# A change to a kernel

A Trainium2 kernel in raw Bass. Each change is traced through the code before it is run; then its result is given, and at the end why.

## The inputs

From the reference program:

~~~python
D_MODEL = 2048
BATCH = 1
SEQ = 256
DEPTH = 1
MLA_HEADS = 8
MLA_Q_RANK = 512
MLA_KV_RANK = 512
MLA_NOPE_DIM = 128
MLA_ROPE_DIM = 64
MLA_V_DIM = 128
FOX_HEADS = 8
FOX_HEAD_DIM = 128
D_FF = 5632
CONV_WIDTH = 3
Q_BLOCK = 128
ROPE_THETA = 10000.0
NORM_EPS = 1e-6
IN_SPLITS = (
    MLA_Q_RANK,
    MLA_KV_RANK,
    MLA_ROPE_DIM,
    FOX_HEADS * FOX_HEAD_DIM,
    FOX_HEADS * FOX_HEAD_DIM,
    FOX_HEADS * FOX_HEAD_DIM,
    FOX_HEADS,
    D_MODEL,
    D_MODEL,
)
D_IN = int(sum(IN_SPLITS))
SPLIT_IDX = [int(v) for v in np.cumsum(IN_SPLITS)[:-1]]
kernel_name = "hybrid_mla_fox_convffn_gated_merge"
_drawn_inputs = setup_inputs
def setup_inputs(seed: int = 0) -> dict:
    key = jax.random.key(seed)
    ks = jax.random.split(key, 20)
    def dense(k, shape, fan_in):
        return jax.random.normal(k, shape, jnp.float32) * fan_in ** -0.5
    def gain(k, n):
        return 1.0 + 0.02 * jax.random.normal(k, (DEPTH, n), jnp.float32)
    x = jax.random.normal(ks[0], (BATCH, SEQ, D_MODEL), jnp.float32)
    offset = jax.random.randint(ks[1], (BATCH, 1), 0, 4096)
    positions = (offset + jnp.arange(SEQ)[None, :]).astype(jnp.int32)
    return {
        "x": x,
        "positions": positions,
        "norm_mix": gain(ks[2], D_MODEL),
        "w_in": dense(ks[3], (DEPTH, D_MODEL, D_IN), D_MODEL),
        "b_forget": 3.0 + 0.5 * jax.random.normal(ks[4], (DEPTH, FOX_HEADS), jnp.float32),
        "norm_q_a": gain(ks[5], MLA_Q_RANK),
        "w_uq": dense(ks[6], (DEPTH, MLA_Q_RANK, MLA_HEADS * (MLA_NOPE_DIM + MLA_ROPE_DIM)), MLA_Q_RANK),
        "norm_kv_a": gain(ks[7], MLA_KV_RANK),
        "w_ukv": dense(ks[8], (DEPTH, MLA_KV_RANK, MLA_HEADS * (MLA_NOPE_DIM + MLA_V_DIM)), MLA_KV_RANK),
        "w_proj_mla": dense(ks[9], (DEPTH, MLA_HEADS * MLA_V_DIM, D_MODEL), MLA_HEADS * MLA_V_DIM),
        "w_proj_fox": dense(ks[10], (DEPTH, FOX_HEADS * FOX_HEAD_DIM, D_MODEL), FOX_HEADS * FOX_HEAD_DIM),
        "w_out": dense(ks[11], (DEPTH, D_MODEL, D_MODEL), D_MODEL),
        "norm_ffn": gain(ks[12], D_MODEL),
        "w_ffn_in": dense(ks[13], (DEPTH, D_MODEL, 2 * D_FF), D_MODEL),
        "w_conv": dense(ks[14], (DEPTH, CONV_WIDTH, 2 * D_FF), CONV_WIDTH),
        "b_conv": 0.02 * jax.random.normal(ks[15], (DEPTH, 2 * D_FF), jnp.float32),
        "w_ffn_out": dense(ks[16], (DEPTH, D_FF, D_MODEL), D_FF),
        "norm_final": 1.0 + 0.02 * jax.random.normal(ks[17], (D_MODEL,), jnp.float32),
    }
def setup_inputs(seed=0):
    import zlib
    import numpy as np
    out = dict(_drawn_inputs(seed))
    spreads = {}
    factors = {'norm_mix': 7.502,
     'norm_q_a': 8.0,
     'norm_kv_a': 8.0,
     'norm_ffn': 3.93,
     'b_conv': 3.925,
     'norm_final': 2.826}
    for name, (base, spread) in spreads.items():
        noise = np.random.default_rng([zlib.crc32(name.encode()), seed]).standard_normal(out[name].shape)
        drawn = base * np.exp(spread * noise) if base else spread * noise
        out[name] = __import__('jax').numpy.asarray(drawn.astype(out[name].dtype))
    for name, factor in factors.items():
        out[name] = (out[name] * factor).astype(out[name].dtype)
    return out
~~~

## The kernel

This version passes the check below. Parts that the changes do not touch are left out, as marked.

~~~python
import math
from contextlib import ExitStack
import numpy as np
import concourse.bass as bass
from concourse import mybir
from concourse.alu_op_type import AluOpType as ALU
P = 128
S = 256
D = 2048
NB = S // P
KD = D // P
RANK = 512
KR = RANK // P
H = 8
HD = 128
ROPE = 64
HALF = ROPE // 2
FF = 5632
KF = FF // P
# ... lines 20 to 32 left out
PIECE = CHUNK // 2
SCORES = 3 * P
KIB = 1024
class Phase:
    def __init__(self, before, trips, widths, dmas=None):
# ... lines 38 to 71 left out
MERGE = Phase(LAST, 4, [PIECE] * 4)
OUT = Phase(MERGE, 2, [PIECE] * 8)
FFN_IN = Phase(OUT, FF // 512, [PIECE] * 8, [2] * 8)
FFN_OUT = Phase(FFN_IN, 2, [PIECE] * 22)
READ_A = {MERGE: 1}
READ_B = {MERGE: 1 + H}
# ... lines 78 to 83 stand in the diff
class Chain:
    def __init__(self, engine, sem):
        self.engine, self.sem, self.base, self.i, self.n, self.per_body = engine, sem, 0, 0, 0, 0
    def body(self, i, per_body, base=None):
# ... lines 88 to 90 left out
    def done(self, instruction):
        self.n += 1
        instruction.then_inc(self.sem, 1)
    def wait(self, back=0):
# ... lines 95 to 98 left out
def hybrid_layer(nc, x, positions, norm_mix, w_in, b_forget, norm_q_a, w_uq, norm_kv_a, w_ukv, w_proj_mla,
# ... lines 100 to 103 left out
    with ctx:
# ... lines 105 to 107 left out
        XT_AT = SPLIT_AT + 32 * KIB
        BIG_AT = XT_AT + 32 * KIB
# ... lines 110 to 114 left out
        def keep(name, shape, dtype=F32):
            t = at(name, shape, small[0], dtype)
            small[0] += -(-4 * int(np.prod(shape[1:])) // 32) * 32
            return t
# ... lines 119 to 123 left out
        gain_final = at("gain_final", [P, D], XT_AT)
        y_out = at("y_out", [P, NB, D], XT_AT + 8 * KIB)
        squares_y = at("squares_y", [P, 2, NB, 512], XT_AT + 24 * KIB)
# ... lines 127 to 140 left out
        def staged(name, shape, dtype=F32):
            t = at(name, shape, stage[0], dtype)
            stage[0] += -(-4 * int(np.prod(shape[1:])) // 32) * 32
            return t
        fqk_hi, fqk_lo = (staged(f"fqk_{n}", [P, 2, S], F32R) for n in ("hi", "lo"))
# ... lines 146 to 156 stand in the diff
        cum_q = staged("cum_q", [P, NB, H])
        cum_now = staged("cum_now", [P, NB])
        top, den, rden = (staged(n, [P, 2, NB]) for n in ("top", "den", "rden"))
        assert stage[0] <= BIG_AT + 87 * KIB, stage[0] - BIG_AT - 87 * KIB
        ones = at("ones", [P, P], BIG_AT + 87 * KIB)
        ident = at("ident", [P, P], BIG_AT + 87 * KIB + 512)
        oT_split = [[at(f"oT_{n}_{m}", [P, H, S], BIG_AT + place * KIB, F32R) for m, place in halves]
                    for n, halves in (("fox", (("hi", 48), ("lo", 56))), ("mla", (("hi", 32), ("lo", 40))))]
# ... lines 165 to 172 left out
        def early_at(name, shape, dtype=F32):
            t = at(name, shape, early[0], dtype)
            early[0] += -(-4 * int(np.prod(shape[1:])) // 32) * 32
            return t
        upto = early_at("upto", [P, S])
        inv_freq = early_at("inv_freq", [P, HALF])
        pos_i = early_at("pos_i", [P, NB], I32)
        pos = early_at("pos", [P, NB])
# ... lines 181 to 187 stand in the diff
        nlf_wide = early_at("nlf_wide", [P, 2, NB, P])
        assert early[0] <= SMALL_AT
# ... lines 190 to 196 stand in the diff
        rstd_wide = keep("rstd_wide", [P, S])
        q_rot_all = at("q_rot_all", [P, NB, H, ROPE], small[0])
        hidden = keep("hidden", [P, 2, 2, S])
        assert small[0] <= nc.sbuf_usable_end, small[0] - nc.sbuf_usable_end
        bank = ctx.enter_context(nc.psum_tensor("bank", [P, 8, 512], F32))
        th = bank[:, 4, :].rearrange("p (t s) -> p t s", s=S)
        def sem(name):
            return ctx.enter_context(nc.semaphore(name))
# ... lines 205 to 208 left out
        pair_read = sems("pair_a_read", "pair_b_read")
# ... lines 210 to 216 left out
        angles_ready, tables_ready, f_abs, f_exp, misc_read, krot_ready, kr_turned, kr_hi_ready, kr_ready = sems(
# ... lines 218 to 221 left out
        class Norm:
            def __init__(self, n):
                self.squared, self.varied, self.rooted, self.scaled, self.turned, self.hi, self.lo = sems(
                    *(f"{n}_{m}" for m in ("squared", "varied", "rooted", "scaled", "turned", "hi", "lo")))
        norm_x, norm_h, norm_cq, norm_ckv, norm_y = (Norm(n) for n in ("x", "h", "cq", "ckv", "y"))
        fox_hi, fox_lo, mla_hi, mla_lo, qrope_ready, qrot_ready, v_turned, bank5_hi, bank7_hi, bank5_lo, bank7_lo = \
            sems("fox_hi", "fox_lo", "mla_hi", "mla_lo", "qrope_ready", "qrot_ready", "v_turned", "bank5_hi",
# ... lines 229 to 239 left out
        last_product, last_added = sems("last_product", "last_added")
        y_ready = sems("y_ready_block_0", "y_ready_block_1_left", "y_ready_block_1_right")
        block = ctx.enter_context(nc.Block())
# ... lines 243 to 247 left out
        def _(sp):
            def load(phase, i, c, *parts):
# ... lines 250 to 253 left out
                wide = len(parts) * n
                rows = raw[slot][:, 0:k * wide].rearrange("p (k n) -> p k n", k=k)
                for t, part in enumerate(parts):
                    sp.dma_start(rows[:, :, t * n:(t + 1) * n], part).then_inc(raw_landed[slot], 16)
            def load_proj(phase, i, c0, j):
                if phase is PROJ0:
                    slot, of_heads = phase.slot(0), w_uq_v.rearrange("p k (h n) -> p k h n", h=H)
                    sp.wait_ge(lo_done, phase.freed(0, 0))
                    for k in range(KR):
                        sp.dma_start(raw[slot][:, k * H * ROPE:(k + 1) * H * ROPE].rearrange("p (h n) -> p h n", h=H),
                                     of_heads[:, k, :, HD:HD + ROPE]).then_inc(raw_landed[slot], 16)
# ... lines 265 to 275 left out
            for quarter in range(4):
                cols = slice(quarter * 512, quarter * 512 + 512)
                sp.dma_start(x_in[:, :, cols], x_blocks[:, :, cols]).then_inc(x_landed[quarter], 16)
# ... lines 279 to 300 left out
            for at0, col, n in ((0, COL_KROPE, ROPE), (ROPE, COL_F, H)):
                sp.dma_start(misc[:, :, at0:at0 + n], w_in_v[:, :, col:col + n]).then_inc(
# ... lines 303 to 338 left out
            for half in range(2):
                cols = slice(half * (D // 2), (half + 1) * (D // 2))
# ... lines 341 to 343 left out
        def rotary_sums(engine, out, b, heads):
            of_cos, of_sin = (t[:, b, 0:heads * ROPE].rearrange("p (h n) -> p h n", n=ROPE) for t in (rot_a, rot_b))
            engine.tensor_tensor(out[:, :, 0:HALF], of_cos[:, :, 0:HALF], of_sin[:, :, HALF:ROPE], ALU.subtract)
            return engine.tensor_tensor(out[:, :, HALF:ROPE], of_cos[:, :, HALF:ROPE], of_sin[:, :, 0:HALF], ALU.add)
        @block.gpsimd
        def _(pool):
            nc.gpsimd.memset(ident[:, :], 0.0).then_inc(pool_chain, 1)
# ... lines 351 to 371 left out
            for b in range(NB):
                pool.wait_ge(q_products, b + 1)
                rotary_sums(nc.gpsimd, q_rot_all[:, b, :, :], b, H).then_inc(qrope_ready, 1)
# ... lines 375 to 383 left out
        def _(act):
            def split_hi(phase, i, p):
# ... lines 386 to 392 left out
                nc.scalar.activation(w_hi[s][:, 0:n], raw[phase.slot(c)][:, p % 2 * n:p % 2 * n + n],
                                     ACT.Copy).then_inc(hi_done, 1)
            def turned_hi(norm, source, gain, out, tiles, at_once=False):
                for k in tiles:
                    act.wait_ge(norm.turned, KR if at_once else k + 1)
                    nc.scalar.activation(out(k), source(k), ACT.Copy,
                                         scale=gain_T[:, gain + k:gain + k + 1]).then_inc(norm.hi, 1)
            def take_root(norm, blocks=slice(0, NB), n=1):
                act.wait_ge(norm.varied, n)
                nc.scalar.activation(root[:, blocks], var[:, blocks], ACT.Sqrt).then_inc(norm.rooted, 1)
# ... lines 403 to 406 left out
            def spread_rstd(b, n):
                act.wait_ge(wide_rstd, n)
                nc.scalar.activation(rstd_wide[:, :], bank[:, b, 0:S], ACT.Copy).then_inc(spread_ready, 1)
            def latent_squares(norm, first, done):
                act.wait_ge(piece_used, done)
                for b in range(NB):
                    nc.scalar.activation(junk[:, b * RANK:(b + 1) * RANK], bank[:, first + b, :], ACT.Square,
                                         accum_out=ss[:, b, 0:1]).then_inc(norm.squared, 1)
# ... lines 415 to 418 left out
            for p in range(10):
# ... lines 420 to 426 left out
                if p >= 8:
                    b = p - 8
                    if b:
                        act.wait_ge(norm_x.squared, b)
                    nc.scalar.activation(junk[:, :], x_in[:, b, :], ACT.Square,
                                         accum_out=ss[:, b, 0:1]).then_inc(norm_x.squared, 1)
# ... lines 433 to 440 left out
            nc.scalar.activation(misc_T[:, :], bank[0:MISC, 4, 0:S], ACT.Copy).then_inc(misc_copied, 1)
# ... lines 442 to 448 left out
            nc.scalar.activation(zln[:, :, :], zexp[:, :, :], ACT.Ln, bias=1.0).then_inc(f_exp, 1)
            for p in range(16, 18):
                split_hi(LATENT, 0, p)
# ... lines 452 to 458 stand in the diff
            for p in range(4, 8):
                split_hi(PROJ0, 0, p)
            take_root(norm_ckv)
# ... lines 462 to 467 left out
            def stage_fox_hi(n):
                act.wait_ge(fox_by_token, n)
                nc.scalar.activation(fqk_hi[:, :, :].rearrange("p a b -> p (a b)"), bank[:, 4, :], ACT.Copy)
                nc.scalar.activation(vT[0][:, :], bank[:, 5, 0:S], ACT.Copy).then_inc(fox_hi, 1)
# ... lines 472 to 477 left out
            def one_head(phase, i, n, first):
# ... lines 479 to 483 left out
                act.wait_ge(piece_used, phase.piece(i, first - 1))
                nc.scalar.activation(mqk_hi[:, :, :].rearrange("p a b -> p (a b)"), bank[:, 6, :], ACT.Copy)
                nc.scalar.activation(vT[1][:, :], bank[:, 7, 0:S], ACT.Copy).then_inc(mla_hi, 1)
# ... lines 487 to 493 stand in the diff
                                     ACT.Copy).then_inc(bank7_hi, 1)
                if phase is LAST:
                    act.wait_ge(o_read[1], H - 1)
# ... lines 497 to 506 left out
                for branch in range(2):
                    act.wait_ge(p_turned[branch], n)
                    nc.scalar.activation(pT_hi[branch][:, :], bank[:, 5 + 2 * branch, 0:SCORES],
                                         ACT.Copy).then_inc(p_hi[branch], 1)
# ... lines 511 to 515 left out
                last.then_inc(pair_read[1], 1)
# ... lines 517 to 519 left out
            def output_hi(branch, heads):
                nc.scalar.activation(oT_split[branch][0][:, heads, :], oT[:, branch, heads, :],
                                     ACT.Copy).then_inc(o_split_hi, 1)
# ... lines 523 to 530 left out
            def merged_hi(n):
                act.wait_ge(merged, n)
                panel = bass.ds((n - 1) * 4, 4)
                nc.scalar.activation(mT_hi[:, panel, :], gates[:, bass.ds((n - 1) * 4 + KD, 4), :], ACT.Copy, scale=0.5).then_inc(m_hi, 1)
# ... lines 535 to 541 left out
            def residual_squares(norm, pair, read, panel):
                squares = squares_h if norm is norm_h else squares_y
                act.wait_ge(pair_read[pair], read)
                for b in range(NB):
                    last = nc.scalar.activation(squares[:, pair, b, :],
                                                h[:, b, panel * 512:panel * 512 + 512], ACT.Square,
                                                accum_out=ss[:, b, panel:panel + 1])
                last.then_inc(norm.squared, 1)
            def turned_panel_hi(n):
# ... lines 551 to 555 left out
                last.then_inc(norm_h.hi, 1)
# ... lines 557 to 580 left out
            def hidden_panel(i, b, n, between):
# ... lines 582 to 590 left out
                act.wait_ge(pair_read[b], i + (READ_A, READ_B)[b][FFN_IN] + 1)
# ... lines 592 to 609 left out
            for i in range(FFN_OUT.trips):
                for p in range(4):
                    split_hi(FFN_OUT, i, p)
                if i == 0:
                    hidden_panel(FFN_IN.trips - 1, 1, 2 * FFN_IN.trips, lambda step: split_hi(FFN_OUT, 0, 4 + step))
                else:
                    residual_squares(norm_y, 1, READ_B[FFN_OUT] + i, 2 * i - 1)
                    split_hi(FFN_OUT, i, 4)
                    split_hi(FFN_OUT, i, 5)
                for p in range(6, 44):
                    split_hi(FFN_OUT, i, p)
# ... lines 621 to 631 stand in the diff
        @block.vector
        def _(dve):
            chain = Chain(dve, dve_chain)
            def split_lo(phase, i, p):
                c, n, s = p // 2, phase.widths[p // 2], phase.split_slot(p)
                dve.wait_ge(hi_done, phase.piece(i, p))
                nc.vector.tensor_tensor(w_lo[s][:, 0:n], raw[phase.slot(c)][:, p % 2 * n:p % 2 * n + n],
                                        w_hi[s][:, 0:n].bitcast(F32), ALU.subtract).then_inc(lo_done, 1)
            def reciprocal_root(norm, squares, panels, width, out=rstd, ready=None, within=None, blocks=slice(0, NB),
                                n=1):
                dve.wait_ge(norm.squared, squares)
                source, sums, mean, rooted, out = ss[:, blocks, 0], newt[:, blocks], var[:, blocks], root[:, blocks], \
                    out[:, blocks]
                if panels > 1:
                    chain.link(nc.vector.reduce_sum(sums, ss[:, blocks, 0:panels], AX.X))
                    source = sums
                if within is not None:
                    for _ in range(2):
                        chain.link(nc.vector.tensor_tensor(sums, source, within[:, blocks], ALU.mult))
                        source = sums
                nc.vector.tensor_scalar(mean, source, 1.0 / width, EPS, ALU.mult, ALU.add).then_inc(norm.varied, 1)
                dve.wait_ge(norm.rooted, n)
                chain.link(nc.vector.reciprocal(out, rooted))
                chain.link(nc.vector.scalar_tensor_tensor(out=sums, in0=out, scalar=-0.5, in1=out, op0=ALU.mult,
                                                          op1=ALU.mult))
                chain.link(nc.vector.tensor_tensor(sums, sums, mean, ALU.mult))
                last = nc.vector.scalar_tensor_tensor(out=out, in0=sums, scalar=1.5, in1=out, op0=ALU.add, op1=ALU.mult)
                if within is not None:
                    chain.link(last)
                    last = nc.vector.tensor_tensor(out, out, within[:, blocks], ALU.mult)
                if ready is None:
                    chain.link(last)
                else:
                    last.then_inc(ready, 1)
                    dve.wait_ge(ready, 1)
# ... lines 667 to 670 left out
            def by_token(tiles, count, ready):
                nc.vector.tensor_tensor(tiles, tiles, rstd_wide[:, :].unsqueeze(1).to_broadcast([P, count, S]),
                                        ALU.mult).then_inc(ready, 1)
            def turned_lo(norm, source, gain, hi, lo, tiles, at_once=False):
                for k in tiles:
                    dve.wait_ge(norm.hi, KR if at_once else k + 1)
                    nc.vector.scalar_tensor_tensor(out=lo(k), in0=source(k), scalar=gain_T[:, gain + k:gain + k + 1],
                                                   in1=hi(k).bitcast(F32), op0=ALU.mult,
                                                   op1=ALU.subtract).then_inc(norm.lo, 1)
# ... lines 680 to 711 left out
            for bits in (5, 13, 21, None):
                part = rest if bits is None else math.floor(rest * 2.0 ** bits) / 2.0 ** bits
# ... lines 714 to 724 left out
            for p in range(2, 10):
# ... lines 726 to 728 left out
                if p == 7:
                    dve.wait_ge(taps_turned, 1)
                    nc.vector.tensor_copy(conv_T[:, :, :, :].rearrange("p a h t -> p (a h t)"), bank[:, 1, 0:8 * KF])
                    nc.vector.tensor_copy(gain_T[:, KD:2 * KD + 2 * KR],
                                          bank[:, 1, 8 * KF:8 * KF + KD + 2 * KR]).then_inc(taps_read, 1)
# ... lines 734 to 740 left out
            last.then_inc(pair_read[1], 1)
# ... lines 742 to 750 left out
            for b in range(NB):
                last = nc.vector.scalar_tensor_tensor(out=zf[:, b, :], in0=misc_of(b, slice(ROPE, MISC)),
                                                      scalar=rstd_x[:, b:b + 1], in1=bf[:, :], op0=ALU.mult, op1=ALU.add)
            chain.link(last)
            nc.vector.scalar_tensor_tensor(out=zabs[:, :, :], in0=zf[:, :, :], scalar=-1.0, in1=zf[:, :, :],
                                           op0=ALU.mult, op1=ALU.max).then_inc(f_abs, 1)
            nc.vector.tensor_scalar(nlf[:, :, :], zf[:, :, :], -1.0, 0.0, ALU.mult, ALU.max)
            for b in range(NB):
                last = rotary_products(b, misc_of(b, slice(0, ROPE)), 1, rstd_x)
# ... lines 760 to 766 stand in the diff
            dve.wait_ge(f_exp, 2)
            nc.vector.tensor_tensor(nlf[:, :, :], nlf[:, :, :], zln[:, :, :], ALU.add).then_inc(nlf_ready, 1)
# ... lines 769 to 775 stand in the diff
            nc.vector.tensor_scalar(cum_q[:, :, :].rearrange("p b h -> p (b h)"), bank[:, 7, 0:NB * H], -1.0, None,
                                    ALU.mult).then_inc(cumq_read, 1)
            for p in range(3, 5):
                split_lo(PROJ0, 0, p)
            for head in range(H):
# ... lines 781 to 783 left out
                if head == 2:
# ... lines 785 to 788 left out
                    last.then_inc(pair_read[0], 1)
# ... lines 790 to 804 left out
            def shift(branch, n, scale, bias):
# ... lines 806 to 811 left out
                nc.vector.tensor_scalar(top[:, branch, :], top[:, branch, :], -1.0, None,
                                        ALU.mult).then_inc(shifted[branch], 1)
            def normalise(branch, n):
                dve.wait_ge(expd[branch], n)
                chain.link(nc.vector.reciprocal(rden[:, branch, :], den[:, branch, :]))
                for b, cols in enumerate((slice(0, P), slice(P, SCORES))):
                    last = nc.vector.tensor_scalar(prob[branch][:, cols], prob[branch][:, cols],
                                                   rden[:, branch, b:b + 1], None, ALU.mult)
                last.then_inc(normed[branch], 1)
            def one_head(phase, i, n, first):
                chain.body(n - 1, HEAD_STEPS, before_heads)
                dve.wait_ge(piece_used, phase.piece(i, first - 5))
                by_token(tiles_of(4, 3), 3, fox_by_token)
                for p in range(2):
                    split_lo(phase, i, first + p)
# ... lines 827 to 834 stand in the diff
                        out=prob[0][:, cols], in0=decay[:, bass.ds(n - 1, 1), 0:P * (b + 1)],
                        scalar=cum_now[:, b:b + 1], in1=mask[:, cols], op0=ALU.add, op1=ALU.add)
                chain.done(last)
                dve.wait_ge(mla_hi, n)
                lo_of(mqk_hi, mqk_lo, bank[:, 6, :]).then_inc(mla_lo, 1)
# ... lines 840 to 846 stand in the diff
                chain.wait()
                shift(0, n, FOX_SCALE, prob[0])
                split_lo(phase, i, first + 6)
# ... lines 850 to 860 left out
                for branch in range(2):
                    dve.wait_ge(p_hi[branch], n)
                    nc.vector.tensor_tensor(pT_lo[branch][:, :], bank[:, 5 + 2 * branch, 0:SCORES],
                                            pT_hi[branch][:, :].bitcast(F32), ALU.subtract).then_inc(p_lo[branch], 1)
# ... lines 865 to 874 left out
            def output_lo(branch, heads, done):
                dve.wait_ge(o_split_hi, done)
                nc.vector.tensor_tensor(oT_split[branch][1][:, heads, :], oT[:, branch, heads, :],
                                        oT_split[branch][0][:, heads, :].bitcast(F32), ALU.subtract).then_inc(o_split, 1)
# ... lines 879 to 888 left out
            def weigh(pair, first, n, done):
                dve.wait_ge(piece_used, done)
# ... lines 891 to 894 left out
                last.then_inc(pair_read[pair], 1)
            def merge_panel(n, done, between):
                weigh(1, KD, n, done)
                dve.wait_ge(pair_read[1], READ_B[MERGE] + n)
                nc.vector.tensor_tensor(gates[panel_of(n, KD)], gates[panel_of(n, 0)], gates[panel_of(n, KD)],
                                        ALU.add).then_inc(merged, 1)
                between()
                dve.wait_ge(m_hi, n)
                nc.vector.scalar_tensor_tensor(out=mT_lo[panel_of(n, 0)], in0=gates[panel_of(n, KD)], scalar=0.5,
                                               in1=mT_hi[panel_of(n, 0)].bitcast(F32), op0=ALU.mult,
                                               op1=ALU.subtract).then_inc(m_lo, 1)
# ... lines 906 to 915 left out
            def add_residual(pair, done, source, panel):
                dve.wait_ge(piece_used, done)
                cols = slice(panel * 512, panel * 512 + 512)
                for b in range(NB):
                    last = nc.vector.tensor_tensor(h[:, b, cols], bank[:, 2 * pair + b, :], source[:, b, cols], ALU.add)
                last.then_inc(pair_read[pair], 1)
            def turned_panel_lo(n):
                dve.wait_ge(norm_h.hi, n + 1)
# ... lines 924 to 928 left out
                last.then_inc(norm_h.lo, 1)
# ... lines 930 to 956 left out
            def hidden_panel(i, b, n, between):
                chain.body(n - 1, PANEL_STEPS, before_ffn)
                nc.vector.tensor_copy(conv_now[:, b, :, :, :],
                                      conv_T[:, :, :, bass.ds((n - 1) * 2, 2)]).then_inc(taps_on, 1)
                dve.wait_ge(piece_used, FFN_IN.piece(i, 8 * b + 7))
                by_token(tiles_of(2 * b, 4), 4, hidden_by_token)
                for part in range(2):
                    dve.wait_ge(first_tap, (n - 1) * 2 + (part + 1))
# ... lines 965 to 972 left out
                last.then_inc(pair_read[b], 1)
# ... lines 974 to 977 left out
                nc.vector.tensor_tensor(hidden[:, 0, :, :], hidden[:, 0, :, :], hidden[:, 1, :, :],
                                        ALU.mult).then_inc(act_ready, 1)
# ... lines 980 to 982 left out
                nc.vector.scalar_tensor_tensor(out=aT_lo[:, tiles, :], in0=hidden[:, 0, :, :], scalar=0.5,
                                               in1=aT_hi[:, tiles, :].bitcast(F32), op0=ALU.mult,
                                               op1=ALU.subtract).then_inc(a_lo, 1)
# ... lines 986 to 993 left out
                hidden_panel(i, 0, i * 2 + 1, lambda step: split_lo(FFN_IN, i, 12 + step))
                split_lo(FFN_IN, i, 14)
                split_lo(FFN_IN, i, 15)
# ... lines 997 to 1011 stand in the diff
                if i == 0:
                    hidden_panel(FFN_IN.trips - 1, 1, 2 * FFN_IN.trips, lambda step: split_lo(FFN_OUT, 0, 4 + step))
                    chain.body(0, 0, before_ffn + 2 * FFN_IN.trips * PANEL_STEPS)
                else:
                    add_residual(1, FFN_OUT.piece(i - 1, 43), h, 2 * i - 1)
                    split_lo(FFN_OUT, i, 4)
                    split_lo(FFN_OUT, i, 5)
                    dve.wait_ge(gain_landed, 16)
                    gain_panel(0)
                for p in range(6, 44):
                    split_lo(FFN_OUT, i, p)
                    if i and p == 8:
                        gain_panel(1)
                    if p == 25:
# ... lines 1026 to 1042 stand in the diff
                return nc.tensor.matmul(out, still, moving, start=start, stop=stop, skip_group_check=True)
            def product(out, still, moving, start, stop):
                mm(out, still[0], moving[0], start, False)
                mm(out, still[0], moving[1], False, False)
                return mm(out, still[1], moving[0], False, stop)
            def weights(phase, p, col, n):
                s = phase.split_slot(p)
                return w_hi[s][:, col:col + n], w_lo[s][:, col:col + n]
# ... lines 1051 to 1062 left out
            def moving_tiles(phase, p, k0, wide, outs, xk, k_last):
                def run():
                    for kk in range(2):
                        k = k0 + kk
                        for b in range(NB):
                            hi, lo = xk(k)
# ... lines 1069 to 1074 left out
            def turn(norm, source, target, tiles):
                for k in tiles:
                    if k >= 4:
                        pe.wait_ge(norm.lo, k - 3)
# ... lines 1079 to 1084 left out
            nc.tensor.transpose(bank[:, 1, 0:KD], mix_rows[:, :], ident[0:KD, 0:KD]).then_inc(mix_turned, 1)
# ... lines 1086 to 1089 left out
            for p in range(8):
                pe.wait_ge(norm_x.lo, 2 * p + 2)
# ... lines 1092 to 1094 left out
                if p == 4:
# ... lines 1096 to 1101 left out
                    nc.tensor.transpose(bank[:, 1, 8 * KF:8 * KF + n_rows], gain_rows[:, :],
                                        ident[0:n_rows, 0:n_rows]).then_inc(taps_turned, 1)
# ... lines 1104 to 1120 left out
            for p in range(10, 18):
                piece(LATENT, 0, p, moving_tiles(LATENT, p, 2 * (p - 10), RANK, lambda b: bank[:, b, :], xk, KD - 1))
                if p == 12:
                    pe.wait_ge(misc_copied, 1)
                    pe.wait_ge(spread_ready, 1)
                    for b in range(NB):
                        last = nc.tensor.transpose(bank[:, 5, b * MISC:(b + 1) * MISC], misc_T[:, b * P:(b + 1) * P],
                                                   ident[0:MISC, 0:MISC])
                    last.then_inc(misc_turned, 1)
                    pe.wait_ge(pair_read[1], 1)
                    turn(norm_cq, cq_n, latent_bank(6), range(KR))
                if p == 15:
# ... lines 1133 to 1139 stand in the diff
                    nc.tensor.matmul(bank[:, 7, 0:H], upto[:, 0:P], nlf[:, 0, :], start=True, stop=True)
                    nc.tensor.matmul(bank[:, 7, H:2 * H], upto[:, P:S], nlf[:, 0, :], start=True, stop=False)
                    nc.tensor.matmul(bank[:, 7, H:2 * H], upto[:, 0:P], nlf[:, 1, :], start=False,
# ... lines 1143 to 1169 left out
            def decay_of(head):
# ... lines 1171 to 1176 left out
                wide = nlf_wide[:, head % 2]
# ... lines 1178 to 1180 left out
                if head == 5:
                    pe.wait_ge(pair_read[0], 1)
# ... lines 1183 to 1189 left out
            pe.wait_ge(norm_ckv.lo, KR)
            pe.wait_ge(decay_read, H)
            project_mla(PROJ0, 0, 10)
            def scores(branch, n, qk_hi, qk_lo, rotary, q_at=0):
                for b in range(NB):
                    out = bank[:, 4 + 2 * branch, b * P:b * P + (b + 1) * P]
                    qs, ks = slice(b * P, (b + 1) * P), slice(0, (b + 1) * P)
# ... lines 1197 to 1203 stand in the diff
                for blk in range(3):
                    last = nc.tensor.transpose(bank[:, 5 + 2 * branch, blk * P:(blk + 1) * P],
                                               prob[branch][:, blk * P:(blk + 1) * P], ident[:, :])
# ... lines 1207 to 1213 left out
            def one_head(phase, i, n, first):
                pe.wait_ge(pair_read[1], n)
                for p in range(8):
                    piece(phase, i, first + p, still_tiles(phase, first + p, 2 * p, 4, 4 * P,
                                                   lambda t: bank[:, 2 + t // 2, t % 2 * S:t % 2 * S + S], xk, KD - 1))
                    if p == 1:
                        pe.wait_ge(qrot_ready, n)
                        pe.wait_ge(mla_hi, n)
                        pe.wait_ge(fox_lo, n)
                        scores(0, n, fqk_hi, fqk_lo, False)
                        for b in range(NB):
# ... lines 1225 to 1232 stand in the diff
                        pe.wait_ge(bank5_lo, n)
                        scores(1, n, mqk_hi, mqk_lo, True, q_at=1)
                    if p == 5:
# ... lines 1236 to 1253 left out
            with pe.Fori(0, MERGE.trips) as i:
                for p in range(8):
                    pair, q = p // 4, p % 4
                    if q == 0:
                        pe.wait_ge(pair_read[pair], i + (READ_A, READ_B)[pair][MERGE])
# ... lines 1259 to 1262 left out
            def moving_panels(phase, i, per_panel, activation, ready, k_last, after=lambda i, p: None, pieces=None):
                for p in range(pieces or 2 * per_panel):
                    pair, q = p // per_panel, p % per_panel
                    if q == 0:
                        pe.wait_ge(pair_read[pair], i + (READ_A, READ_B)[pair][phase])
                    pe.wait_ge(*ready(q))
# ... lines 1269 to 1271 left out
            def turn_residual(n):
                pe.wait_ge(pair_read[n % 2], (READ_A, READ_B)[n % 2][OUT] + n // 2 + 1)
                if n >= 2:
                    pe.wait_ge(norm_h.lo, n - 1)
# ... lines 1276 to 1289 left out
            def ffn_in_body(i, first):
                for p in range(16):
                    pair, q = p // 8, p % 8
                    if q == 0:
                        pe.wait_ge(pair_read[pair], i + (READ_A, READ_B)[pair][FFN_IN])
                    if first:
                        pe.wait_ge(norm_h.lo, q // 2 + 1)
# ... lines 1297 to 1299 left out
                    if first and p == 2:
                        pe.wait_ge(norm_h.lo, 3)
# ... lines 1302 to 1304 left out
                ffn_in_body(i, False)
            def hidden_tile(k):
                return aT_hi[:, k, :], aT_lo[:, k, :]
# ... lines 1308 to 1321 stand in the diff
def kernel(**inputs):
    import concourse.bacc as bacc
    from concourse.bass_utils import run_bass_kernel_spmd
# ... lines 1325 to 1334 left out
~~~

## The check

Each version is built for the chip and then run in the instruction-level simulator with its race detector on. The run must end, and the outputs must be finite and agree with the reference within bounds. A version can fail by a data race, a semaphore race, a deadlock, NaN or inf, wrong values, a read of memory that it has not written, or a refusal by the build. The simulator fills memory that was never written with NaN and refuses most reads of bytes that still belong to an earlier tile.

## Change 1, to the kernel above

~~~diff
--- before.py
+++ after.py
@@ -78,6 +78,7 @@
 for _phase, _before in ((OUT, MERGE), (FFN_IN, OUT), (FFN_OUT, FFN_IN)):
     READ_A[_phase] = READ_A[_before] + _before.trips
     READ_B[_phase] = READ_B[_before] + _before.trips
+LAST_PARTS = ((0, D - 512, D), (1, D - 512, D - 256), (1, D - 256, D))
 O_GROUPS = ((1, slice(0, 4)), (1, slice(4, H - 1)), (1, slice(H - 1, H)), (0, slice(0, 4)), (0, slice(4, H)))
 GROUPS_READ = (1, 1, 2, 3, 4, 4, 5, 5)
 TILES_AT = {1: (4, 6), 3: (6, 8), 6: (8, 10), 7: (10, 12), 8: (12, 14), 9: (14, 16)}
@@ -146,11 +147,11 @@
         fv_hi, fv_lo = (staged(f"fv_{n}", [P, NB, HD], F32R) for n in ("hi", "lo"))
         mqk_hi, mqk_lo = (staged(f"mqk_{n}", [P, 2, S], F32R) for n in ("hi", "lo"))
         mv_hi, mv_lo = (staged(f"mv_{n}", [P, NB, HD], F32R) for n in ("hi", "lo"))
-        qr_hi, qr_lo = (staged(f"qr_{n}", [ROPE, S], F32R) for n in ("hi", "lo"))
-        kr_hi, kr_lo = (staged(f"kr_{n}", [ROPE, S], F32R) for n in ("hi", "lo"))
+        qr_parts, kr_hi = (staged(n, [2 * ROPE, S], F32R) for n in ("qr_parts", "kr_hi"))
+        kr_lo = staged("kr_lo", [ROPE, S], F32R)
         prob = [staged(f"prob_{n}", [P, SCORES]) for n in ("fox", "mla")]
         pT_hi, pT_lo = ([staged(f"pT_{n}_{m}", [P, SCORES], F32R) for n in ("fox", "mla")] for m in ("hi", "lo"))
-        q_rot = staged("q_rot", [P, NB, ROPE])
+        q_rot = staged("q_rot", [P, NB, 2, ROPE])
         vT = [staged(f"vT_{n}", [P, S]) for n in ("fox", "mla")]
         mask = staged("mask", [P, SCORES])
         decay = staged("decay", [P, H, S])
@@ -181,7 +182,7 @@
         ang, turns, redu = (early_at(n, [P, 2, NB, HALF]) for n in ("ang", "turns", "redu"))
         bf = early_at("bf", [P, H])
         zf, zabs, zexp, zln, nlf = (early_at(n, [P, NB, H]) for n in ("zf", "zabs", "zexp", "zln", "nlf"))
-        k_rot = early_at("k_rot", [P, NB, ROPE])
+        k_rot = early_at("k_rot", [P, NB, 2, ROPE])
         cos_t, sin_t = (early_at(n, [P, NB, HALF]) for n in ("cos_t", "sin_t"))
         misc_T = early_at("misc_T", [MISC, S])
         rot_a, rot_b = (early_at(f"rot_{n}", [P, NB, H * ROPE]) for n in ("a", "b"))
@@ -190,7 +191,7 @@
         gain_T = keep("gain_T", [P, 2 * KD + 2 * KR])
         conv_T = keep("conv_T", [P, 4, 2, KF])
         conv_now = keep("conv_now", [P, 2, 4, 2, 2])
-        ss = keep("ss", [P, NB, 4])
+        ss = keep("ss", [P, NB, 5])
         var, root, rstd, newt = (keep(n, [P, NB]) for n in ("var", "root", "rstd", "newt"))
         rstd_x = keep("rstd_x", [P, NB])
         spare = keep("spare", [P, 4])
@@ -452,7 +453,7 @@
             for p in range(2):
                 split_hi(PROJ0, 0, p)
             act.wait_ge(kr_turned, 1)
-            nc.scalar.activation(kr_hi[:, :], bank[0:ROPE, 6, 0:S], ACT.Copy).then_inc(kr_hi_ready, 1)
+            nc.scalar.activation(kr_hi[:, :], bank[:, 6, 0:S], ACT.Copy).then_inc(kr_hi_ready, 1)
             for p in range(2, 4):
                 split_hi(PROJ0, 0, p)
             latent_squares(norm_ckv, 0, LATENT.piece(0, 17))
@@ -487,7 +488,7 @@
                 split_hi(phase, i, first + 4)
                 split_hi(phase, i, first + 5)
                 act.wait_ge(v_turned, n)
-                nc.scalar.activation(qr_hi[:, :], bank[0:ROPE, 5, S:2 * S], ACT.Copy)
+                nc.scalar.activation(qr_parts[:, :], bank[:, 5, S:2 * S], ACT.Copy)
                 nc.scalar.activation(fv_hi[:, :, :].rearrange("p a b -> p (a b)"), bank[:, 5, 0:S],
                                      ACT.Copy).then_inc(bank5_hi, 1)
                 nc.scalar.activation(mv_hi[:, :, :].rearrange("p a b -> p (a b)"), bank[:, 7, 0:S],
@@ -621,11 +622,12 @@
                     if p == 25:
                         residual_squares(norm_y, 0, READ_A[FFN_OUT] + i + 1, 2 * i)
             nc.scalar.activation(spare[:, 3:4], rstd_x[:, 0:1], ACT.Sqrt)
-            for b in range(NB):
-                act.wait_ge(last_added, b + 1)
-                nc.scalar.activation(squares_y[:, 1, b, :], h[:, b, D - 512:D], ACT.Square,
-                                     accum_out=ss[:, b, 3:4]).then_inc(norm_y.squared, 1)
-                take_root(norm_y, slice(b, b + 1), b + 1)
+            for n, (b, left, right) in enumerate(LAST_PARTS):
+                act.wait_ge(last_added, n + 1)
+                nc.scalar.activation(squares_y[:, 1, b, left % 512:left % 512 + right - left], h[:, b, left:right],
+                                     ACT.Square, accum_out=ss[:, b, 3 + n // 2:4 + n // 2]).then_inc(norm_y.squared, 1)
+                if right == D:
+                    take_root(norm_y, slice(b, b + 1), b + 1)
             act.wait_ge(norm_y.scaled, 1)
             nc.scalar.activation(y_out[:, 1, D // 2:D], y_out[:, 1, D // 2:D], ACT.Copy,
                                  scale=rstd[:, 1:2]).then_inc(y_ready[2], 1)
@@ -760,7 +762,8 @@
             last.then_inc(misc_read, 1)
             dve.wait_ge(misc_read, 1)
             for b in range(NB):
-                last = rotary_sums(nc.vector, k_rot[:, b:b + 1, :], b, 1)
+                for copy in range(2):
+                    last = rotary_sums(nc.vector, k_rot[:, b, copy:copy + 1, :], b, 1)
             last.then_inc(krot_ready, 1)
             split_lo(LATENT, 0, 16)
             split_lo(LATENT, 0, 17)
@@ -769,7 +772,7 @@
             for p in range(2):
                 split_lo(PROJ0, 0, p)
             dve.wait_ge(kr_hi_ready, 1)
-            nc.vector.tensor_tensor(kr_lo[:, :], bank[0:ROPE, 6, 0:S], kr_hi[:, :].bitcast(F32),
+            nc.vector.tensor_tensor(kr_lo[:, :], bank[0:ROPE, 6, 0:S], kr_hi[0:ROPE, :].bitcast(F32),
                                     ALU.subtract).then_inc(kr_ready, 1)
             split_lo(PROJ0, 0, 2)
             dve.wait_ge(cumq_done, 1)
@@ -827,8 +830,10 @@
                 stage_fox_lo(n)
                 for p in range(2, 4):
                     split_lo(phase, i, first + p)
-                nc.vector.tensor_copy(q_rot[:, :, :], q_rot_all[:, :, bass.ds(n - 1, 1), :].rearrange(
-                    "p b h n -> p b (h n)")).then_inc(qrot_ready, 1)
+                for copy in range(2):
+                    last = nc.vector.tensor_copy(q_rot[:, :, copy, :], q_rot_all[:, :, bass.ds(n - 1, 1), :].rearrange(
+                        "p b h n -> p b (h n)"))
+                last.then_inc(qrot_ready, 1)
                 chain.link(nc.vector.tensor_copy(cum_now[:, :], cum_q[:, :, bass.ds(n - 1, 1)]))
                 for b, cols in enumerate((slice(0, P), slice(P, SCORES))):
                     last = nc.vector.scalar_tensor_tensor(
@@ -840,7 +845,8 @@
                 split_lo(phase, i, first + 4)
                 split_lo(phase, i, first + 5)
                 dve.wait_ge(bank5_hi, n)
-                nc.vector.tensor_tensor(qr_lo[:, :], bank[0:ROPE, 5, S:2 * S], qr_hi[:, :].bitcast(F32), ALU.subtract)
+                lower = qr_parts[ROPE:2 * ROPE, :]
+                nc.vector.tensor_tensor(lower, bank[ROPE:2 * ROPE, 5, S:2 * S], lower.bitcast(F32), ALU.subtract)
                 lo_of(fv_hi, fv_lo, bank[:, 5, 0:S]).then_inc(bank5_lo, 1)
                 dve.wait_ge(bank7_hi, n)
                 lo_of(mv_hi, mv_lo, bank[:, 7, 0:S]).then_inc(bank7_lo, 1)
@@ -997,15 +1003,13 @@
             ffn_in_body(0, True)
             with dve.Fori(1, FFN_IN.trips) as i:
                 ffn_in_body(i, False)
-            def gain_panel(panel, blocks=range(NB)):
-                if len(blocks) == NB:
-                    dve.wait_ge(pair_read[panel % 2], (READ_A, READ_B)[panel % 2][FFN_OUT] + panel // 2 + 1)
-                else:
-                    dve.wait_ge(last_added, blocks[0] + 1)
-                cols = slice(panel * 512, panel * 512 + 512)
-                for b in blocks:
-                    last = nc.vector.tensor_tensor(y_out[:, b, cols], h[:, b, cols], gain_final[:, cols], ALU.mult)
-                return last
+            def gain_part(b, left, right):
+                return nc.vector.tensor_tensor(y_out[:, b, left:right], h[:, b, left:right], gain_final[:, left:right],
+                                               ALU.mult)
+            def gain_panel(panel):
+                dve.wait_ge(pair_read[panel % 2], (READ_A, READ_B)[panel % 2][FFN_OUT] + panel // 2 + 1)
+                for b in range(NB):
+                    gain_part(b, panel * 512, panel * 512 + 512)
             for i in range(FFN_OUT.trips):
                 for p in range(4):
                     split_lo(FFN_OUT, i, p)
@@ -1026,17 +1030,18 @@
                         add_residual(0, FFN_OUT.piece(i, 21), h, 2 * i)
                     if i and p == 27:
                         gain_panel(2)
-            for b in range(NB):
+            for n, (b, left, right) in enumerate(LAST_PARTS):
                 block = slice(b, b + 1)
-                dve.wait_ge(last_product, b + 1)
-                nc.vector.tensor_tensor(h[:, b, D - 512:D], bank[:, 2 + b, :], h[:, b, D - 512:D],
-                                        ALU.add).then_inc(last_added, 1)
-                gained = gain_panel(3, range(b, b + 1))
-                chain.done(gained)
-                reciprocal_root(norm_y, 4 + b, 4, D, ready=norm_y.scaled if b else None, blocks=block, n=b + 1)
-                cols = slice(0, D // 2 if b else D)
-                nc.vector.tensor_scalar(y_out[:, b, cols], y_out[:, b, cols], rstd[:, block], None,
-                                        ALU.mult).then_inc(y_ready[b], 1)
+                dve.wait_ge(last_product, n + 1)
+                nc.vector.tensor_tensor(h[:, b, left:right], bank[:, 2 + b, left % 512:left % 512 + right - left],
+                                        h[:, b, left:right], ALU.add).then_inc(last_added, 1)
+                dve.wait_ge(last_added, n + 1)
+                chain.done(gain_part(b, left, right))
+                if right == D:
+                    reciprocal_root(norm_y, 4 + n, 4 + b, D, ready=norm_y.scaled if b else None, blocks=block, n=b + 1)
+                    cols = slice(0, D // 2 if b else D)
+                    nc.vector.tensor_scalar(y_out[:, b, cols], y_out[:, b, cols], rstd[:, block], None,
+                                            ALU.mult).then_inc(y_ready[b], 1)
         @block.tensor
         def _(pe):
             def mm(out, still, moving, start, stop):
@@ -1133,7 +1138,8 @@
                     pe.wait_ge(norm_cq.lo, KR)
                     pe.wait_ge(krot_ready, 1)
                     for b in range(NB):
-                        last = nc.tensor.transpose(bank[0:ROPE, 6, b * P:(b + 1) * P], k_rot[:, b, :], ident[:, :])
+                        last = nc.tensor.transpose(bank[:, 6, b * P:(b + 1) * P],
+                                                   k_rot[:, b, :, :].rearrange("p t n -> p (t n)"), ident[:, :])
                     last.then_inc(kr_turned, 1)
                 if p == 16:
                     pe.wait_ge(nlf_ready, 1)
@@ -1197,7 +1203,8 @@
                     last = product(out, (qk_hi[:, q_at, qs], qk_lo[:, q_at, qs]),
                                    (qk_hi[:, 1 - q_at, ks], qk_lo[:, 1 - q_at, ks]), True, not rotary)
                     if rotary:
-                        last = product(out, (qr_hi[:, qs], qr_lo[:, qs]), (kr_hi[:, ks], kr_lo[:, ks]), False, True)
+                        mm(out, qr_parts[:, qs], kr_hi[:, ks], False, False)
+                        last = mm(out, qr_parts[0:ROPE, qs], kr_lo[:, ks], False, True)
                 last.then_inc(scores_done[branch], 1)
             def turn_probabilities(branch, n):
                 pe.wait_ge(normed[branch], n)
@@ -1225,8 +1232,8 @@
                             cols = slice(b * P, (b + 1) * P)
                             nc.tensor.transpose(bank[:, 5, cols], vT[0][:, cols], ident[:, :])
                             nc.tensor.transpose(bank[:, 7, cols], vT[1][:, cols], ident[:, :])
-                            last = nc.tensor.transpose(bank[0:ROPE, 5, S + b * P:S + (b + 1) * P], q_rot[:, b, :],
-                                                       ident[:, :])
+                            last = nc.tensor.transpose(bank[:, 5, S + b * P:S + (b + 1) * P],
+                                                       q_rot[:, b, :, :].rearrange("p t n -> p (t n)"), ident[:, :])
                         last.then_inc(v_turned, 1)
                     if p == 3:
                         pe.wait_ge(mla_lo, n)
@@ -1308,14 +1315,15 @@
             for i in range(FFN_OUT.trips):
                 moving_panels(FFN_OUT, i, 22, hidden_tile, lambda q: (a_lo, q + 1), KF - 1,
                               pieces=2 * 22 - SPLIT_SLOTS * (i == FFN_OUT.trips - 1))
-            for b in range(NB):
+            for n, (b, left, right) in enumerate(LAST_PARTS):
                 tokens = slice(b * P, (b + 1) * P)
+                col, wide = left % 512, right - left
                 for k in range(KF - 2 * SPLIT_SLOTS, KF):
                     p, kk = 22 + k // 2, k % 2
-                    if b == 0 and kk == 0:
+                    if n == 0 and kk == 0:
                         pe.wait_ge(lo_done, FFN_OUT.piece(FFN_OUT.trips - 1, p))
-                    last = product(bank[:, 2 + b, :], [part[:, tokens] for part in hidden_tile(k)],
-                                   weights(FFN_OUT, p, kk * 512, 512), False, k == KF - 1)
+                    last = product(bank[:, 2 + b, col:col + wide], [part[:, tokens] for part in hidden_tile(k)],
+                                   weights(FFN_OUT, p, kk * 512 + col, wide), False, k == KF - 1)
                 last.then_inc(last_product, 1)
 NAMES = ["x", "positions", "norm_mix", "w_in", "b_forget", "norm_q_a", "w_uq", "norm_kv_a", "w_ukv", "w_proj_mla",
          "w_proj_fox", "w_out", "norm_ffn", "w_ffn_in", "w_conv", "b_conv", "w_ffn_out", "norm_final"]
~~~

### Trace

1. Hunks in the diff's order.
 - `LAST_PARTS` is new: (0,1536,2048), (1,1536,1792), (1,1792,2048).
 - Staged buffers: `qr_parts` and `kr_hi` become [128,256], `kr_lo` stays [64,256], `qr_hi`/`qr_lo` go, and `q_rot` doubles.
 - `k_rot` doubles, and `ss` goes from 4 to 5 columns.
 - ACT: `kr_hi` and `qr_parts` copy all 128 partitions of banks 6 and 5. The tail loop has three parts.
 - DVE: two copies go into `k_rot` and `q_rot`, `kr_lo` reads `kr_hi[0:ROPE]`, and the low half of q is formed in place in `qr_parts[64:128]`. `gain_panel` is split up and the tail has three parts.
 - PE: the k and q rotary transposes write 128 partitions, rotary scores take two matmuls, and the last products are cut into three parts.

2. Space. Old rotary buffers: 4 × 1024 = 4096 bytes; new: 3 × 1024 = 3072. `q_rot` goes from 512 to 1024. The staged total falls by 512, so its assert holds. `k_rot` adds 512 to the early area, and `ss` goes from 32 to 64 bytes (40 padded). Those starting addresses are left out, so neither sum can be formed; the growth is small.

3. Does the shift bring a staged buffer under a later overlay? The printed staged sizes come to about 37 KiB and must end by 87 KiB, so staging starts at or below about 50 KiB. It can overlap `oT_fox_lo` at 56 to 64 KiB. `prob_fox` moves down 1024 bytes and may enter that range. Fox `output_lo` for the last heads needs their fox outputs, which follow the transposes that read `prob[0]`. That dependency covers this move. The staging start itself is left out.

4. k path. `k_rot[:, b, copy:copy+1, :]` is [128,1,64], which `rotary_sums` splits at 32. Four calls run, and `krot_ready` sits on the last; VectorE's queue is strict FIFO. PE waits `krot_ready` and `norm_cq.lo` ≥ KR, then transposes [128,128] with the full `ident`. Rows 64 to 127 of bank 6 were cq tiles whose low parts have already been taken. ACT waits `kr_turned`; DVE waits `kr_hi_ready` before reading bank 6 and `kr_hi[0:64]`. Shapes agree at [64,256].

5. q path, first head. Both `tensor_copy` calls write disjoint 64-wide slices, and `qrot_ready` is on the second. The transposes write bank 5 columns 256:512 on all partitions. ACT waits `v_turned` ≥ 1, then writes all of `qr_parts`; `bank5_hi` is on the next ACT instruction.

6. Is the in-place subtraction legal and ordered? `lower` starts at partition 64, as does the bank slice. There is one PSUM input and one SBUF input, and input and output have identical patterns, so each element is read before its own replacement. `dve.wait_ge(bank5_hi, n)` precedes it. PE waits `bank5_lo` ≥ n, raised by the next DVE instruction. For a middle head, n = 4, ACT's overwrite waits `v_turned` ≥ 4, which PE reaches after head 3's scores in program order; matmuls complete in order. For n = 8 the pattern is the same. No race appears here.

7. Is the arithmetic complete? The old product was hi·hi + hi·lo + lo·hi. The 128-row matmul gives q_hi·k_hi + q_lo·k_hi, because `kr_hi` holds two copies of k_hi. The 64-row matmul gives q_hi·k_lo. All three terms remain, and `stop` falls on the last. Both operands start at partition 0 in each matmul.

8. Tail counts. Panels 0, 1 and 2 each raise `norm_y.squared` once: 3. The parts raise it to 4, 5 and 6. DVE calls `reciprocal_root` with n=0: 4 squares, 4 panels; with n=2: 6 squares, 5 panels. The `accum_out` columns are 3, 3 and 4, since `3 + n // 2` gives 3, 3, 4. Block 0's column 4 is never read. `varied` reaches 1 then 2, matching `take_root(..., b + 1)`; `rooted` likewise. Nothing waits in a cycle.

9. Removed waits. `gain_panel` held `dve.wait_ge(last_added, blocks[0] + 1)`; the loop now has `dve.wait_ge(last_added, n + 1)` before `gain_part`. For n=1 the gain's `chain.done` counts before the links of n=2, and the scaled `y_out` is written after those links. ACT's right half waits `norm_y.scaled`. `y_ready[0]` and `y_ready[1]` are each raised once under `if right == D`. The bodies of `Chain.wait` and the SP stores are left out, but the count is only extended.

10. Tail banks. Which banks do PE and DVE hold at once? Part 0 uses bank 2, columns 0:512; part 1 uses bank 3, columns 0:256; part 2 uses bank 3, columns 256:512. After part 1, `last.then_inc(last_product, 1)` brings `last_product` to 2, and PE goes straight on. The only wait in this loop is `if n == 0 and kk == 0: pe.wait_ge(lo_done, ...)`, so part 2 has none.

11. DVE meanwhile passes `dve.wait_ge(last_product, n + 1)` with n=1 and reads `bank[:, 3, 0:256]` on all 128 partitions. PE is then writing `bank[:, 3, 256:512]` on all 128 partitions, 2·SPLIT_SLOTS tiles of three 256-column matmuls. Columns are disjoint, so no byte is shared and no bits are cleared (start is False throughout). But the Trainium skill's PSUM page says that a TensorE write and a VectorE read in one bank and 32-partition quadrant at once are a collision, at disjoint columns too; the hardware does not arbitrate, and reads return wrong data.

12. Could another line separate them? Before the change, part b=0 was in bank 2 and b=1 in bank 3, so DVE's read of bank 2 met PE in bank 3, and its read of bank 3 came after PE's last matmul. Now part 2 waits neither for `last_added` nor for anything else DVE raises. DVE may be delayed by part 0's root, but nothing forces it past the end of part 2. Nothing orders these two accesses.

13. Remaining tail operands: `left % 512` gives 0, 0, 256, and the weight slice at `kk * 512 + col` stays inside its piece. `squares_y[:, 1, 1, 0:256]` and `256:512` are disjoint.

14. Weighing. The rotary packing, counts and buffers hold. The one fault found is bank 3 being written by PE for part 2 while DVE may read part 1 from the same bank and quadrants. No values or deadlock problem precedes it. The forecast is a PSUM bank conflict; the doubt is whether the detector counts disjoint columns of one bank.

Verdict before the run: it fails with a data race (chance of passing: 36 in 100).

### Result

The version failed with a data race.

~~~text
PsumBankConflict: PSUM bank conflict (core 0): DVE READ(bank) and the earlier PE WRITE(bank) both use PSUM bank 3, partitions 0-31, and nothing orders them: the earlier instruction is PE instruction #10126 and engine DVE is only synchronized with PE instructions through #10105.
Prior Instruction I-8778 :  PE Matmult out=[dt.float32@bank_set+1792:[[4096, 128], [1, 256]]] in=[dt.float32r@w_hi_3_56_set+256:[[1024, 128], [1, 256]], dt.float32r@aT_lo_116_set+10880:[[11264, 128], [1, 128]]] start_tensor_calc=False stop_tensor_calc=False tile_size=(128, 128) tile_position=(0, 0) 
Current Instruction I-3608 : DVE TensorTensor wait:S[last_product]>=2 out=[dt.float32@h_118_set+3584:[[4096, 128], [1, 256]]] in=[dt.float32@bank_set+1536:[[4096, 128], [1, 256]], dt.float32@h_118_set+3584:[[4096, 128], [1, 256]]] op=AluOpType.add  update:S[last_added]++1
~~~

## Trying a fix

Steps 10 to 12 found it: PE instruction #10126 writes part 2 at `bank` offset 1792, while the DVE add released by `last_product` >= 2 reads part 1 at 1536, both in bank 3. Part 2 must wait until that add has raised `last_added` to 2.

~~~diff
--- before.py
+++ after.py
@@ -1319,4 +1319,6 @@
                 tokens = slice(b * P, (b + 1) * P)
                 col, wide = left % 512, right - left
+                if col:
+                    pe.wait_ge(last_added, n)
                 for k in range(KF - 2 * SPLIT_SLOTS, KF):
                     p, kk = 22 + k // 2, k % 2
~~~

Only part 2 has a nonzero `col`, so PE waits there for two completed adds, and its bank 3 writes follow the DVE read. DVE's second add needs `last_product` >= 2, already raised, and part 0's root needs only ACT and DVE, so no cycle forms. The third `last_added` increment follows PE's wait. Part 1 still overlaps block 0's tail. The remaining risk is a later fault in the tail or a left-out space total. Chance of passing: 90 in 100.

The patched version passed the check.

The run confirms that no bank conflict is left in the simulator; the patched version was not run on a chip. The patch cures the fault and keeps all three parts. "Part 2 must wait" is too strict: a bank of its own would serve too, if the earlier products of those columns were accumulated there as well, since part 2 adds to them with `start` False. The patch gives up overlapping part 1's add with part 2's products, and PE also waits behind block 0's root and scaling, queued on DVE before that add. No other printed place needs mending.

## Why change 1 failed

The rule that decides the case is in the Trainium skill's PSUM page: the unit of conflict is bank × 32-partition quadrant, so disjoint columns do not help. Before the change each block's last panel was one part in its own bank, so DVE's read of bank 2 met PE in bank 3, and its read of bank 3 waited for PE's last matmul.

On a chip. It is exposed too (not run): that page measures TensorE writes against VectorE reads at disjoint columns raising `PSUM_COLLISION`, with mostly wrong data read, when the two engines' access streams overlap in time.

The trace in hindsight. Steps 10 to 12 decided it. Recounted: staged change 1024 - 512 = 512 bytes less, squares 4, 5, 6, `accum_out` columns 3, 3, 4, root waits on 4 and 6. The result settles the doubt in step 14: the checker does count disjoint columns of one bank. Step 3 rested on the left-out staging start and the unseen order of `output_lo`; step 9 rested partly on the left-out `Chain` body. The patched version keeps the rotary packing of steps 4 to 7 and the tail counts of step 8, so those hold in the simulator. No second fault showed.

To carry over. When a PSUM result is cut into column parts so that VectorE or ScalarE can start on one while TensorE computes the next, check that the parts lie in different banks or quadrants, or that the later writes wait for the earlier read; disjoint columns of one bank are not enough.
